# A change to a kernel

A Trainium2 kernel in raw Bass. Each change is traced through the code before it is run; then its result is given, and at the end why.

## The inputs

From the reference program:

~~~python
D_MODEL = 1024
BATCH = 1
SEQ = 256
DEPTH = 2
GRID_W = 64
CTX_LEN = 256
N_MIXERS = 3
N_MOD = 9
FFN_DIM = 2816
EPS = 1e-6
HYENA_ORDER = 2
HYENA_SHORT_K = 3
HYENA_EMB = 33
HYENA_BANDS = (HYENA_EMB - 1) // 2
HYENA_FILTER_HIDDEN = 64
HYENA_FAST_DECAY = 0.3
HYENA_SLOW_DECAY = 1.5
HYENA_DECAY_TARGET = 1e-2
SSM_INNER = 2 * D_MODEL
SSM_HEAD_DIM = 64
SSM_HEADS = SSM_INNER // SSM_HEAD_DIM
SSM_GROUPS = 8
HEADS_PER_GROUP = SSM_HEADS // SSM_GROUPS
SSM_STATE = 128
SSM_CONV_K = 3
SSM_CHUNK = 128
SSM_BC_DIM = SSM_GROUPS * SSM_STATE
SSM_CONV_DIM = SSM_INNER + 2 * SSM_BC_DIM
SSM_IN_DIM = SSM_INNER + SSM_CONV_DIM + 2 * SSM_HEADS
MLA_HEADS = 16
MLA_NOPE = 64
MLA_ROPE = 32
MLA_V = 64
MLA_Q_RANK = 768
MLA_KV_RANK = 256
MLA_QK = MLA_NOPE + MLA_ROPE
MLA_SCALE = MLA_QK ** -0.5
MLA_DOWN = MLA_Q_RANK + MLA_KV_RANK + MLA_ROPE
ROPE_AXIS = MLA_ROPE // 2
ROPE_BASE = 10000.0
Q_BLOCK = 128
N_HYENA = (DEPTH + N_MIXERS - 1) // N_MIXERS
N_MLA = DEPTH // N_MIXERS
~~~

The reference program's inputs, by name, type and shape:

~~~text
x: float32 [1, 256, 1024]
c: float32 [1, 1024]
ctx: float32 [1, 256, 1024]
c_ctx: float32 [1024]
ada_w: float32 [2, 1024, 9216]
ada_b: float32 [2, 9216]
ffn_in: float32 [2, 2, 1024, 5632]
ffn_out: float32 [2, 2, 2816, 1024]
hy_in_w: float32 [1, 1024, 3072]
hy_in_b: float32 [1, 3072]
hy_conv_w: float32 [1, 3, 3072]
hy_conv_b: float32 [1, 3072]
hy_pos_w1: float32 [1, 33, 64]
hy_pos_b1: float32 [1, 64]
hy_freq: float32 [1, 64]
hy_pos_w2: float32 [1, 64, 64]
hy_pos_b2: float32 [1, 64]
hy_pos_w3: float32 [1, 64, 4096]
hy_bias: float32 [1, 2, 1024]
hy_out_w: float32 [1, 1024, 1024]
hy_out_b: float32 [1, 1024]
mb_in_w: float32 [1, 1024, 6208]
mb_conv_w: float32 [1, 3, 4096]
mb_conv_b: float32 [1, 4096]
mb_dt_bias: float32 [1, 2, 32]
mb_A_log: float32 [1, 2, 32]
mb_D: float32 [1, 32]
mb_norm_w: float32 [1, 2048]
mb_out_w: float32 [1, 2048, 1024]
mla_w_down: float32 [0, 1024, 1056]
mla_q_norm: float32 [0, 768]
mla_w_uq: float32 [0, 768, 1536]
mla_kv_norm: float32 [0, 256]
mla_w_ukv: float32 [0, 256, 2048]
mla_w_o: float32 [0, 1024, 1024]
final_norm_w: float32 [1024]
~~~

## The kernel

This version passes the check below. Parts that the changes do not touch are left out, as marked.

~~~python
from contextlib import ExitStack, contextmanager
import concourse.bass as bass
from concourse import mybir
F32 = mybir.dt.float32
F32R = mybir.dt.float32r
ALU = mybir.AluOpType
ACT = mybir.ActivationFunctionType
AX = mybir.AxisListType
P = 128
D = 1024
DT = D // P
L = 256
NT = 2 * L
# ... lines 14 to 32 left out
class Ada:
    def __init__(self, plan, loads):
        self.load = plan["load"]
        plan["load"] += loads
        self.end = plan["load"]
def ada_place(tile):
    m = tile + FIRST_M
    return m // MODT, m % MODT
V_ADA = 0
# ... lines 42 to 56 stand in the diff
PI_DOWN = 3.1415925
class Chain:
    def __init__(self, eng, sem):
        self.eng, self.sem, self.base, self.n = eng, sem, 0, 0
    def mark(self, ins):
        ins.then_inc(self.sem, 1)
        self.n += 1
    def sync(self):
        self.eng.wait_ge(self.sem, self.base + self.n)
    def __call__(self, ins):
        self.mark(ins)
# ... lines 68 to 86 left out
        self.w, self.raw, self.q, self.h = plan["w"], plan["w"], plan["q"], plan["h"]
        self.gate, self.conv, self.zf, self.norm = plan["gate"], plan["conv"], plan["zf"], plan["norm"]
        for name, add in (("w", w), ("q", q), ("h", h), ("gate", gate),
                          ("conv", conv), ("zf", zf), ("norm", norm)):
            plan[name] += add
def build(nc, t, out, kscr, afscr, cscr):
    plan = dict(w=0, q=0, h=0, gate=1, conv=3, zf=3, norm=0)
    P0 = Place(plan, q=16, h=DT)
    ffn_in, ffn_out, norms = {}, {}, {}
# ... lines 96 to 101 left out
        ffn_in[key] = Place(plan, w=FT, q=FT, gate=FT)
        ffn_out[key] = Place(plan, w=2 * DT, h=DT)
# ... lines 104 to 110 left out
    HYDFT = Place(plan, w=2)
# ... lines 112 to 125 left out
    with ExitStack() as ctx:
        top = [16512]
        def at(name, shape, dt, offset):
            return nc.alloc_sbuf_tensor_at(name, shape, dt, offset=offset)
# ... lines 130 to 139 left out
        def sem(name):
            return ctx.enter_context(nc.semaphore(name))
        KB = 1024
# ... lines 143 to 151 left out
        big = room(88 * KB)
# ... lines 153 to 155 left out
        hyu = at("hyu", [P, 24, NT], F32, big + 40 * KB)
        kst = [at(f"kst{i}", [P, 5, 512], F32, big + 10 * i * KB) for i in range(2)]
        dft = at("dft", [P, 1280], F32, big + 20 * KB)
# ... lines 159 to 166 left out
        decay = at("decay", [P, 2, D], F32, big + 56 * KB)
# ... lines 168 to 179 left out
        raw = [sb(f"raw{i}", [CW]) for i in range(2)]
# ... lines 181 to 185 left out
        prod = [at(f"prod{i}", [P, 4, 512], F32, o_w + (8 + 16 * i) * KB) for i in range(2)]
        assert HYDFT.w % 2 == 0
        o = [o_w]
        def core(name, cols, parts=P):
# ... lines 190 to 199 left out
        mask = core("mask", [3, P])
        btok = at("btok", [P, 2, D], F32, o_w)
        tt = [sb(f"tt{i}", [NT]) for i in range(4)]
        o_tt = o_w + 32 * KB
        dts = at("dts", [P, 8, L], F32, o_tt)
        cb0 = at("cb0", [P, D], F32, o_tt + 4 * KB)
        pp = [sb(f"pp{i}", [NT]) for i in range(2)]
        csx = tt[0:2] + pp + [at(f"csx{i}", [P, 2 * L], F32, o_raw + (MBOUT.w + 1) % 2 * 8 * KB + 2 * i * KB)
# ... lines 208 to 214 stand in the diff
        ada_rawf = [at(f"ada_rawf{i}", [P, D], F32, big + (40 + 44 * i) * KB) for i in range(2)]
        ada_rawo = [at(f"ada_rawo{i}", [P, D], F32, o_xl + 4 * i * KB) for i in range(2)]
        ada_rawx = [at(f"ada_rawx{i}", [P, D], F32, big + (56 + 4 * i) * KB) for i in range(2)]
        ada_rawh = [at(f"ada_rawh{i}", [P, D], F32, big + 4 * i * KB) for i in range(2)]
# ... lines 219 to 221 left out
        vecs = sb("vecs", [V_ALL])
        mods = [sb(f"mods{i}", [MODT, 2]) for i in range(2)]
        small = sb("small", [129])
# ... lines 225 to 230 left out
        ident = small[:, 0:P]
        mask0 = small[:, P:P + 1]
        banks = [ctx.enter_context(nc.psum_tensor(f"banks{i}", [P, 2, 512], F32)) for i in range(4)]
        bank = [banks[i // 2][:, i % 2, :] for i in range(8)]
        raw_in = [sem(f"raw_in{i}") for i in range(2)]
# ... lines 236 to 245 left out
        s_dft = sem("s_dft")
# ... lines 247 to 253 left out
        p_ready = sem("p_ready")
# ... lines 255 to 269 left out
        dve_own = sem("dve_own")
# ... lines 271 to 292 left out
        y_hi = sem("y_hi")
        y_lo = sem("y_lo")
        vt_t = sem("vt_t")
# ... lines 296 to 303 stand in the diff
        cv_silu = sem("cv_silu")
        dt_v = sem("dt_v")
        dt_e = sem("dt_e")
# ... lines 307 to 357 left out
        def _(sp):
            def load(r, src, k, n):
                slot = r % 2
                dst = raw[slot][:, 0:k * n].rearrange("p (k n) -> p k n", n=n)
                sp.dma_start(dst, src).then_inc(raw_in[slot], 16)
# ... lines 363 to 376 left out
            def c_load(which, dst):
                sp.dma_start(dst[:], cscr[which].partition_broadcast(P)).then_inc(cb_in, 16)
            def ada_stream(pl, count, src, k, n, ada_pl, loads, pieces, every, bases):
                begin(pl)
                for j in range(count):
# ... lines 382 to 386 left out
                    if j == 1:
                        if pl.w:
                            sp.wait_ge(w_used, pl.w)
                        else:
                            sp.wait_ge(fil_mm, 16)
                            sp.wait_ge(p_ready, 16)
# ... lines 393 to 400 left out
            def ffn_out_src(view):
                return lambda m, half: view[:, half * 11:half * 11 + 11, ds(m * P, P)]
            def ffn_stream(key, view_in, view_out):
# ... lines 404 to 408 left out
                ada_stream(ffn_in[key], FT, ffn_in_src(view_in), 8, 256, ada_in_ffn[key], IN_LOADS, ada_rawf, 2, bases_in)
                ada_stream(ffn_out[key], 2 * DT, ffn_out_src(view_out), 11, P, ada_out_ffn[key], OUT_LOADS, ada_rawo, 2,
                           lambda: c_load(1, cb1o))
            def ffn_out_stream(pl, view):
                stream(pl, 2 * DT, ffn_out_src(view), 11, P)
            sp.dma_start(small[:], t["c_small"]).then_inc(s_cst, 16)
            for d in range(2):
# ... lines 416 to 422 stand in the diff
                    sp.dma_start(hT[:], rows(t["x_t"])).then_inc(s_x, 16)
                sp.dma_start(ada_k[k][:], t["ada_first"][k * P:k * P + P, :]).then_inc(k_in[k], 16)
            def one_base(key):
                sp.wait_ge(rms_bc, norms[key].norm + 1)
                c_load(1, cb1)
# ... lines 428 to 435 stand in the diff
                    sp.wait_ge(raw_in[1], 16 * ((HYDFT.raw + 1) // 2 + 1))
                if j >= 2:
                    sp.wait_ge(w_lo, HYOUT.w - 1 + j)
                load(HYOUT.raw + j, hyo_v[:, :, j * 256:j * 256 + 256], 8, 256)
# ... lines 440 to 443 left out
            load(DTP.raw, mbi_v[:, :, MB_IN - P:MB_IN], 8, P)
            for j in range(4):
                sp.wait_ge(w_lo, CP.w - 1 + j)
                load(CP.raw + j, mbi_v[:, :, INNER + 3072 + j * 256:INNER + 3328 + j * 256], 8, 256)
            for j in range(8):
                sp.wait_ge(w_lo, ZP.w - 1 + j)
                load(ZP.raw + j, mbi_v[:, :, j * 256:j * 256 + 256], 8, 256)
# ... lines 451 to 480 left out
        def _(act):
            def split_hi(n, cols, r_slot, r_uses, w_free):
                act.wait_ge(raw_in[r_slot], r_uses * 16)
                if w_free is not None and w_free > 0:
                    act.wait_ge(w_used, w_free)
                return act.activation(wh[n % 2][:, 0:cols], raw[r_slot][:, 0:cols], ACT.Copy).then_inc(w_hi, 1)
# ... lines 487 to 490 left out
            def hi_tile(q, uses, dst, src=None):
                act.wait_ge(p_ready, uses)
                act.activation(dst, src if src is not None else pp[q % 2][:, :], ACT.Copy).then_inc(p_hi, 1)
# ... lines 494 to 499 left out
            def norm_hi(key, layer, k0, n, w):
# ... lines 501 to 503 left out
                for k in range(DT):
                    act.wait_ge(p_ready, pl.q + k + 1)
# ... lines 506 to 514 left out
            def ffn(key, layer, k0, ada, after, n=NT):
                pi, po = ffn_in[key], ffn_out[key]
# ... lines 517 to 522 left out
                def pair(i, last):
                    act.wait_ge(w_used, i * 2 + (pi.w + 1))
                    act.wait_ge(p_ready, i * 2 + pi.q)
                    if n == L:
                        for u in range(2):
                            act.activation(tt[2 + u][:, 0:n], bank[u][:, n:2 * n], ACT.Copy).then_inc(half_in, 1)
# ... lines 529 to 535 left out
                        act.wait_ge(w_used, i * 2 + (pi.w + 2))
                        for u in range(2):
                            act.activation(acc[:, u * n:u * n + n], bank[2 + u][:, n:2 * n], ACT.Copy).then_inc(half_in, 1)
# ... lines 539 to 552 left out
                act.wait_ge(p_ready, pi.q + FT)
# ... lines 554 to 580 left out
            act.dma_start(vecs[:], t["vec_cols"]).then_inc(s_vec, 16)
# ... lines 582 to 589 left out
            act.activation(rs[:, 17:18], eps[:], ACT.Copy).then_inc(z_free, 3)
            act.activation(rs[:, 18:19], eps[:], ACT.Copy).then_inc(cv_silu, 2)
# ... lines 592 to 594 left out
            act.wait_ge(s_dft, 32)
            act.activation(dfh[:], dft[:], ACT.Copy).then_inc(dft_hi, 1)
# ... lines 597 to 652 left out
            def turned_hi(conv, j0, j1):
                for j in range(j0, j1):
                    act.wait_ge(vt_t, conv * 8 + j + 1)
                    act.activation(xh[:, TURN[j], :], bank[turn_bank(conv, j)][:], ACT.Copy).then_inc(vt_hi, 1)
            def hy_in_pair(i, last):
                for u in range(2):
                    if i == 2 and u == 0:
                        act.dma_start(par[64:128, 0:1], t["mb_dt_bias"][0].rearrange("d (h o) -> (d h) o", o=1)).then_inc(s_par, 16)
                        act.dma_start(par[64:128, 1:2], t["mb_A_log"][0].rearrange("d (h o) -> (d h) o", o=1)).then_inc(s_par, 16)
# ... lines 662 to 665 left out
                    if last and u == 1:
                        act.wait_ge(ada_av, 2 * ADA_HY.end)
                        act.dma_start(ksb[:], kscr).then_inc(spec_ld, 16)
                        act.wait_ge(raw_in[HYDFT.raw % 2], 16 * (HYDFT.raw // 2 + 1))
                        act.wait_ge(w_used, HYDFT.w - 1)
                        act.activation(wh[0][:, 0:1024], raw[0][:, 0:1024], ACT.Copy).then_inc(w_hi, 2)
# ... lines 672 to 674 left out
                    if last and u == 1:
                        turned_hi(0, 0, 2)
                    for s in range(2):
                        m = 2 * HY_ORDER[2 * i + u] + s
                        act.wait_ge(hy_ready, i * 4 + u * 2 + s + 1)
                        act.activation(tt[s][:], bank[2 * u + s][:], ACT.Identity,
# ... lines 681 to 692 stand in the diff
                if j:
                    split_hi(HYOUT.w + j, CW, r % 2, r // 2 + 1, HYOUT.w + j - 1)
                if j:
# ... lines 696 to 699 left out
            pl = ffn_in["01"]
            split_hi(pl.w, CW, pl.raw % 2, pl.raw // 2 + 1, pl.w - 1)
            ffn("01", 0, 6, True, ffn_in["10"])
# ... lines 703 to 705 left out
            def conv_chunk(pl, j, split, dst, n, t0):
                u, first = j % 2, pl.conv - 3
                act.wait_ge(w_used, pl.w + j + 1)
                for s in range(2):
                    m = j * 2 + s
                    act.wait_ge(cv_silu, first + m + 1)
                    act.activation(tt[t0 + s][:, 0:n], bank[2 * u + s][:, 0:n], ACT.Identity,
                                   bias=vecs[:, V_MB_CB + first + m:V_MB_CB + first + m + 1],
                                   scale=vecs[:, V_MB_CW + CONVT + first + m:V_MB_CW + CONVT + first + m + 1]).then_inc(cv_in, 1)
# ... lines 715 to 751 left out
            for b in range(4):
                act.wait_ge(tb_mm, b + 1)
                if b == 0:
                    act.dma_start(mask[:].rearrange("p a n -> p (a n)"), t["c_mask"]).then_inc(s_mask, 16)
                act.activation(btok[:, b // 2, (b % 2) * 512:(b % 2) * 512 + 512], bank[6 + b % 2][:],
                               ACT.Copy).then_inc(tb_out, 1)
            for g in range(GROUPS):
                act.wait_ge(st_mm, g + 1)
                act.activation(ssb[:, :, g * 256:g * 256 + 256], bank[4 + g % 2][:].rearrange("p (a n) -> p a n", a=2),
                               ACT.Copy).then_inc(st_out, 1)
# ... lines 762 to 768 left out
            def d_x(g):
                act.wait_ge(tr_mm, 8 + 2 * (g // 2) + 2)
                for m in (2 * g, 2 * g + 1):
                    act.activation(xb[:, 0, m, :], xb[:, 0, m, :], ACT.Copy, scale=dcol[:, m:m + 1]).then_inc(dx_done, 1)
# ... lines 773 to 790 left out
            act.wait_ge(raw_in[MBOUT.raw % 2], 16 * (MBOUT.raw // 2 + 1))
            act.activation(mwh[:], raw[MBOUT.raw % 2][:], ACT.Copy).then_inc(w_hi, 1)
# ... lines 793 to 799 left out
            for g in range(GROUPS):
                act.wait_ge(p_ready, MBN.q + g + 1)
                act.activation(ynh[:, 2 * g:2 * g + 2, :].rearrange("p a n -> p (a n)"), ppn[g % 4][:],
                               ACT.Copy).then_inc(p_hi, 1)
# ... lines 804 to 815 left out
        def _(dve):
            own = Chain(dve, dve_own)
            def split_lo(n_slot, count, cols, r_slot):
                dve.wait_ge(w_hi, count)
                dve.tensor_tensor(wl[n_slot][:, 0:cols], raw[r_slot][:, 0:cols],
                                  wh[n_slot][:, 0:cols].bitcast(F32), ALU.subtract).then_inc(w_lo, 1)
            def next_lo(pl, i, u, per, cols=CW):
                split_lo((pl.w + u + 1) % 2, i * per + (pl.w + u + 2), cols, (pl.raw + u + 1) % 2)
            def ada_weigh(n, pieces, c_ctx, bases, free=3):
                if bases:
                    dve.wait_ge(cb_in, 16 * bases)
                for i in range(2):
                    layer, m = ada_place(2 * n + i)
                    dve.wait_ge(ada_in[i], 16 * (n + 1))
                    half = 0.5 if m // DT in (2, 8) else 1.0
# ... lines 831 to 848 left out
            def norm(key, layer, k0, w, n=NT):
# ... lines 850 to 857 left out
                def second_lo():
                    dve.wait_ge(w_hi, w.w + 2)
                    dve.tensor_tensor(wl[second][:], raw[(w.raw + 1) % 2][:], wh[second][:].bitcast(F32),
                                      ALU.subtract).then_inc(w_lo, 1)
                def scaled(k):
                    if key in SCALED:
                        dve.wait_ge(xs_done, SCALED[key] * DT + k + 1)
                        dve.tensor_tensor(xt[:, k, :], xs[:, k, :], bank[7][:], ALU.mult).then_inc(p_ready, 1)
                        return
                    for g in range(n // L):
                        tok = slice(g * L, g * L + L)
                        ins = dve.scalar_tensor_tensor(xt[:, k, tok], hT[:, k, tok], m[:, DT * (k0 + 1) + k, g:g + 1],
                                                       bank[7][:, tok], ALU.mult, ALU.mult)
                    ins.then_inc(p_ready, 1)
                def low(k):
                    dve.wait_ge(p_hi, pl.q + k + 1)
                    for g in range(n // L):
                        tok = slice(g * L, g * L + L)
# ... lines 876 to 892 left out
            def ffn(key, layer, k0, ada, after, n=NT):
                norm(key, layer, k0, ffn_in[key], n)
                pi, po = ffn_in[key], ffn_out[key]
                def gate_lo(i):
                    for u in range(2):
                        dve.wait_ge(p_hi, i * 2 + (pi.q + u + 1))
                        dve.tensor_tensor(gl[:, i * 2 + u, 0:n], pp[(pi.q + u) % 2][:, 0:n],
                                          gh[:, i * 2 + u, 0:n].bitcast(F32), ALU.subtract).then_inc(p_lo, 1)
                def pair(i, last):
# ... lines 902 to 909 left out
                    if n == L:
                        dve.wait_ge(w_used, i * 2 + (pi.w + 1))
                        for u in range(2):
                            dve.wait_ge(half_in, i * 4 + u + 1)
                            dve.tensor_tensor(tt[2 + u][:, 0:n], tt[2 + u][:, 0:n], bank[u][:, 0:n], ALU.add).then_inc(half_sum, 1)
# ... lines 915 to 918 left out
                    dve.wait_ge(w_used, i * 2 + (pi.w + 2))
# ... lines 920 to 925 left out
                    for u in range(2):
                        dve.wait_ge(gate_ready, i * 2 + (pi.gate + u + 1))
                        pp_free(i * 2 + (pi.q + u))
                        dve.tensor_tensor(pp[(pi.q + u) % 2][:, 0:n], tt[u][:, 0:n],
                                          acc[:, u * n:u * n + n] if n == L else bank[2 + u][:, 0:n],
                                          ALU.mult).then_inc(p_ready, 1)
# ... lines 932 to 948 left out
            def take_mods():
# ... lines 950 to 952 left out
                dve.tensor_tensor(mods[0][:, 0:2 * DT, :].rearrange("p (g s) c -> p s g c", s=4),
                                  bank[7][:].rearrange("p (s g c) -> p s g c", s=4, g=4)[:, :, :, 0:2],
                                  vecs[:, V_ADA:V_ADA + 2 * DT].rearrange("p (g s) -> p s g", s=4).unsqueeze(3)
                                  .to_broadcast([P, 4, 4, 2]), ALU.add).then_inc(mods_out, 1)
# ... lines 957 to 968 left out
            def hidden(layer):
# ... lines 970 to 977 left out
                for part in TWO_PI:
                    own(dve.scalar_tensor_tensor(arg, cyc, -part, arg, ALU.mult, ALU.add))
# ... lines 980 to 984 left out
            for layer in range(2):
                rows_ = vecs[:, V_ADA + MODT * layer:V_ADA + MODT * layer + MODT].rearrange("p (i k) -> p i k", k=DT)
                own.mark(dve.tensor_scalar(rows_[:, 1:9:3, :], rows_[:, 1:9:3, :], 1.0, None, ALU.add))
                own.mark(dve.tensor_scalar(rows_[:, 2:9:6, :], rows_[:, 2:9:6, :], 0.5, None, ALU.mult))
# ... lines 989 to 991 left out
            dve.tensor_scalar(hsm[:, 2, :], hsm[:, 4, :], rs[:, 22:23], None, ALU.mult).then_inc(hid_odd, 1)
            def filter_tap(q):
                unit, n = q // 4, q % 4 // 2
# ... lines 995 to 1002 stand in the diff
                if unit > 1 and j == 0:
                    dve.wait_ge(spec_mm, 5 * (unit - 1))
                dve.tensor_tensor(fel[unit % 2][:, j % 2, j // 2, :], tapv[q % 4][:],
                                  feh[unit % 2][:, j % 2, j // 2, :].bitcast(F32), ALU.subtract).then_inc(p_lo, 1)
            dve.wait_ge(s_w3, 48)
            for q0, q1 in ((0, 8), (8, 12), (12, 16)):
                for q in range(q0, q1):
                    filter_tap(q)
                    if q == 1:
                        dve.wait_ge(dft_hi, 1)
                        dve.tensor_tensor(dfl[:], dft[:], dfh[:].bitcast(F32), ALU.subtract).then_inc(dft_lo, 1)
# ... lines 1014 to 1018 left out
            open_lo(ffn_in["00"])
# ... lines 1020 to 1023 left out
            def turned_lo(conv, j0, j1):
                for j in range(j0, j1):
                    b = TURN[j]
                    dve.wait_ge(vt_hi, conv * 8 + j + 1)
                    dve.tensor_tensor(xl[:, b, :], bank[turn_bank(conv, j)][:], xh[:, b, :].bitcast(F32),
                                      ALU.subtract).then_inc(vt_lo, 1)
            def hy_in_pair(i, last):
                for u in range(2):
                    if last and u == 1:
                        dve.wait_ge(w_hi, HYDFT.w + 2)
                        dve.tensor_tensor(wl[0][:, 0:1024], raw[0][:, 0:1024], wh[0][:, 0:1024].bitcast(F32),
                                          ALU.subtract).then_inc(w_lo, 2)
# ... lines 1036 to 1041 left out
                    for s in range(2):
                        m = 2 * HY_ORDER[2 * i + u] + s
                        src = tt[s][:].rearrange("p (a n) -> p a n", a=2)
                        dst = hyu[:, m, :].rearrange("p (a n) -> p a n", a=2)
# ... lines 1046 to 1051 left out
                        dve.scalar_tensor_tensor(dst[:, :, 0:L - 1], src[:, :, 1:L], tap(2), dst[:, :, 0:L - 1],
                                                 ALU.mult, ALU.add).then_inc(hy_ready, 1)
# ... lines 1054 to 1058 left out
            def spectrum(conv, unit):
                x = conv * 4 + unit
                for o, n in enumerate(HALVES):
                    ft = n % 2
                    a, b_ = (ft, 2 + ft) if n < 2 else (2 + ft, 4 if ft == 0 else ft)
                    dve.wait_ge(fwd_mm, 2 * x + o // 2 + 1)
                    c0 = x * 4 + o
                    if c0 >= 2:
                        dve.wait_ge(y_sum, c0 - 1)
                    w0, w1 = tt[2 * (o % 2)], tt[2 * (o % 2) + 1]
# ... lines 1069 to 1101 stand in the diff
                for um in range(2):
                    m = (j - 1) * 2 + um
                    if m == 6:
                        dve.wait_ge(hy_half, 1)
                    else:
                        dve.wait_ge(w_used, HYOUT.w + j)
                    for w in range(2):
                        own.mark(dve.tensor_scalar(
                            tt[2 + um][:, w * L:w * L + L], bank[(j - 1) % 2 * 2 + um][:, w * L:w * L + L],
                            vecs[:, V_HY_OUT_B + m:V_HY_OUT_B + m + 1], mods[0][:, 5 * DT + m, w:w + 1],
                            ALU.add, ALU.mult))
                    own.sync()
                    dve.tensor_tensor(hT[:, m, :], hT[:, m, :], tt[2 + um][:], ALU.add).then_inc(h_done, 1)
            open_lo(ffn_in["01"])
            ffn("01", 0, 6, True, ffn_in["10"])
            ffn("10", 1, 0, True, XB)
            norm("mb", 1, 3, XB)
            def taps(pl, i, u, s, n, t0):
                m = i * 4 + (u * 2 + s)
                first = pl.conv - 3
                src = bank[2 * u + s][:, 0:n].rearrange("p (a n) -> p a n", n=L)
                dst = tt[t0 + s][:, 0:n].rearrange("p (a n) -> p a n", n=L)
# ... lines 1124 to 1127 left out
                dve.scalar_tensor_tensor(dst[:, :, 0:L - 1], src[:, :, 1:L], tap(2), dst[:, :, 0:L - 1],
                                         ALU.mult, ALU.add).then_inc(conv_free, 1)
# ... lines 1130 to 1187 left out
            dve.tensor_tensor(dts[b, 3, :], rs[b, cx], pp[0][b, cx], ALU.subtract).then_inc(dt_v, 1)
# ... lines 1189 to 1202 left out
            def token_major(x):
                c, T = x % 8 // 2, x % 2
# ... lines 1205 to 1222 left out
            def exponents(h):
# ... lines 1224 to 1229 left out
                dve.scalar_tensor_tensor(d_[:, P:2 * P], af[:, 0, P:L], tkd[:, 1, h:h + 1], af[:, 1, P:L],
                                         ALU.add, ALU.min).then_inc(d_done, 1)
# ... lines 1232 to 1269 left out
            def normed(g):
# ... lines 1271 to 1278 left out
                ins.then_inc(p_ready, 1)
# ... lines 1280 to 1282 left out
            dve.tensor_tensor(wl[MBOUT.w % 2][:], raw[r][:], mwh[:].bitcast(F32), ALU.subtract).then_inc(w_lo, 1)
# ... lines 1284 to 1303 left out
        def _(pool):
            def lo_tile(q, uses, dst, hi):
                pool.wait_ge(p_hi, uses)
                n = dst.shape[-1]
                pool.tensor_tensor(dst, pp[q % 2][:, 0:n], hi.bitcast(F32), ALU.subtract).then_inc(p_lo, 1)
# ... lines 1309 to 1313 left out
            def add_square(pl, i, um, n):
                pool.wait_ge(sq_done, i * 2 + (pl.h + um + 1))
                pool.wait_ge(acc_done, i * 2 + (pl.h + um))
                pool.tensor_tensor(acc[:, 0:n], acc[:, 0:n], tt[um][:, 0:n], ALU.add).then_inc(acc_done, 1)
            def add_squares(pl, zeroed, n=NT):
                pool.wait_ge(acc_zero, zeroed)
                if pl.h == 0:
                    for i in range(DT // 2):
                        for um in range(2 if i < DT // 2 - 1 else 1):
# ... lines 1323 to 1325 left out
                            pool.tensor_tensor(acc[:, 0:n], acc[:, 0:n], tt[um][:, 0:n], ALU.add).then_inc(acc_done, 1)
# ... lines 1327 to 1330 left out
            def ffn(key, zeroed, n=NT):
                pi = ffn_in[key]
                pool.wait_ge(p_lo, pi.q + FT)
                clear(key, 2 * ada_in_ffn[key].end if key in ada_in_ffn else 0)
                add_squares(ffn_out[key], zeroed, n)
            pool.memset(acc[:], 0.0).then_inc(acc_zero, 1)
            add_squares(P0, 1)
            ffn("00", 2)
# ... lines 1339 to 1349 stand in the diff
            add_squares(HYOUT, 3)
            ffn("01", 4)
            ffn("10", 5)
# ... lines 1353 to 1359 left out
            for g in range(GROUPS):
                pool.wait_ge(p_hi, MBN.q + g + 1)
                pool.tensor_tensor(ynl[:, 2 * g:2 * g + 2, :].rearrange("p a n -> p (a n)"), ppn[g % 4][:],
                                   ynh[:, 2 * g:2 * g + 2, :].rearrange("p a n -> p (a n)").bitcast(F32),
                                   ALU.subtract).then_inc(p_lo, 1)
# ... lines 1365 to 1367 left out
        def _(pe):
# ... lines 1369 to 1445 left out
            def ffn(key, n=NT):
                if key != "00":
                    norm(key, n)
                pi, po = ffn_in[key], ffn_out[key]
                x0 = norms[key].q
                def pair(i):
                    if i == 0:
                        pe.wait_ge(gate_ready, pi.gate)
                        first_pair(pi, x0, n)
                    for u in range(2 if i else 0):
                        pe.wait_ge(w_lo, i * 2 + (pi.w + u + 1))
                        if u == 0:
                            pe.wait_ge(gate_ready, i * 2 + pi.gate)
                        else:
                            pe.wait_ge(p_ready, i * 2 + pi.q)
# ... lines 1461 to 1463 left out
                def mpair(i, last):
                    for um in range(2):
                        pe.wait_ge(h_done, i * 2 + (po.h + um - 1))
                        for half in range(2):
# ... lines 1468 to 1470 left out
                            if u == 0:
                                pe.wait_ge(p_lo, pi.q + FT - 2)
                            for kk in range(11):
                                k = half * 11 + kk
                                if k == FT - 2 and um == 0:
                                    pe.wait_ge(p_lo, pi.q + FT)
# ... lines 1477 to 1494 left out
            def filters(unit):
                c = unit // 2 * D + unit % 2 * 512
                for j in range(4):
                    if unit:
                        pe.wait_ge(p_ready, unit * 4 + j - 3)
# ... lines 1500 to 1502 left out
            def spectra(unit, k0, k1):
                for kt in range(k0, k1):
# ... lines 1505 to 1508 left out
                    for k in range(2):
                        pe.wait_ge(p_lo, unit * 4 + 2 * k + eo + 1)
                        lo = k * 512 + kt * P if kt < 4 else 1024 + k * P
                        dst, x_hi, x_lo = bank[4 + x % 2][:], feh[unit % 2][:, eo, k, :], fel[unit % 2][:, eo, k, :]
# ... lines 1513 to 1557 left out
                    two_tiles((HYIN.w + u) % 2, 2 * u, norms["hy"].q)
            for i in range(6):
                hy_pair(i, i == 5)
            def turn(conv, j0, j1):
# ... lines 1562 to 1568 stand in the diff
                        pe.wait_ge(vt_lo, j - 3)
                    for c in range(4):
                        ins = pe.transpose(bank[turn_bank(conv, j)][:, c * P:c * P + P],
                                           hyu[:, (0 if conv else 16) + (b % 2) * 4 + c, (b // 2) * P:(b // 2) * P + P], ident)
                    ins.then_inc(vt_t, 1)
            def transform(conv, unit):
                x = conv * 4 + unit
                seg, half = unit // 2, unit % 2
                for o, ft in enumerate(HALVES):
                    if x and o % 2 == 0:
                        pe.wait_ge(cm_mul, 4 * x - 2 + o)
                    elif x == 0 and o:
                        pe.wait_ge(z_free, HYIN.zf + 21 + ft)
                    for k in range(2):
                        b = (2 * seg + k) * 2 + half
                        pe.wait_ge(vt_lo, conv * 8 + 2 * unit + k + 1)
# ... lines 1585 to 1605 stand in the diff
            pe.wait_ge(w_lo, HYDFT.w + 2)
            pe.wait_ge(z_free, HYIN.zf + 22)
            for conv in range(2):
                transform(conv, 0)
                turn(conv, 4, 8)
                if conv == 0:
# ... lines 1612 to 1624 stand in the diff
                pe.wait_ge(w_lo, HYOUT.w + j + 1)
                if j > 1:
                    pe.wait_ge(h_done, HYOUT.h + 2 * j - 2)
# ... lines 1628 to 1680 left out
            def turn_x(x):
                seg, c4, T = 1 - x // 8, x % 8 // 2, x % 2
# ... lines 1683 to 1799 left out
            for j in range(2, DT):
                pe.wait_ge(w_lo, MBOUT.w + j + 1)
                pe.wait_ge(h_done, MBOUT.h + j - 1)
                for k in range(IT):
                    ins = mm3(bank[4 + j % 2][:, 0:L], (MBOUT.w + j) % 2, k * P, ynh[:, k, :], ynl[:, k, :], k == 0, k == IT - 1)
# ... lines 1805 to 1811 stand in the diff
    n = 2 * L
    f32 = np.float32
    tok = np.arange(L)
    ang = 2 * math.pi * ((tok[:, None] * np.arange(L)[None, :]) % n) / n
    alt = np.where(tok % 2, -1.0, 1.0)
    cos, sin = np.cos(ang), -np.sin(ang)
    im = sin.copy()
    im[:, 0] = alt
# ... lines 1820 to 1832 stand in the diff
    a = (f32(2.0 * math.pi / L) * tok.astype(f32)[:, None] * bands[None, :]).astype(f32)
    z = np.concatenate([tl[:, None], np.cos(a), -np.sin(a)], 1)
    deltas = np.abs(np.linspace(math.log(1e-2) / 1.5, math.log(1e-2) / 0.3, D, dtype=f32))
    dec = np.exp(-tl[:, None] * deltas[None, :]).reshape(2, P, D).transpose(1, 0, 2).reshape(P, 2 * D)
    small = np.concatenate([np.eye(P), np.ones((P, 1))], 1)
    small[0, P] = 0
    s, tt_ = np.arange(P)[:, None], np.arange(P)[None, :]
    f = np.where(tt_ >= s, 1.0, 0.0)
# ... lines 1841 to 1847 stand in the diff
    vec = np.concatenate([np.reshape(a[n], (-1, P)) for n in VEC_ROWS], 0).T
    c = np.concatenate([np.reshape(a[n], (DT, P)) for n in ("c", "c_ctx")], 0)
    w = a["ada_w"]
    rest = np.concatenate([w[0][:, 2 * D:].T, w[1].T], 0)
    pos = np.zeros((P, HPK), np.float32)
    pos[0:33, 0:256] = _constants()["c_z"]
    for h in range(2):
        pos[0:33, 256 + 64 * h:320 + 64 * h] = a["hy_pos_w1"][0]
        pos[0:64, 384 + 64 * h:448 + 64 * h] = a["hy_pos_w2"][0]
        for n, name in enumerate(("hy_pos_b1", "hy_freq", "hy_pos_b2")):
            pos[64 * h:64 * h + 64, 512 + n] = a[name][0]
    return {k: np.ascontiguousarray(v) for k, v in dict(
        x_t=x, vec_cols=vec, c_rows=c, c_cols=c.T, ada_first=w[0][:, :2 * D], ada_rest=rest, hy_pos=pos).items()}
# ... lines 1861 to 1879 left out
~~~

## The check

Each version is built for the chip and then run in the instruction-level simulator with its race detector on. The run must end, and the outputs must be finite and agree with the reference within bounds. A version can fail by a data race, a semaphore race, a deadlock, NaN or inf, wrong values, a read of memory that it has not written, or a refusal by the build. The simulator fills memory that was never written with NaN and refuses most reads of bytes that still belong to an earlier tile.

## Change 1, to the kernel above

~~~diff
--- before.py
+++ after.py
@@ -42,15 +42,14 @@
 V_HY_IN_B = 144
 V_HY_CW = 168
 V_HY_CB = 240
-V_HY_BIAS = 264
-V_HY_OUT_B = 280
-V_MB_CW = 288
-V_MB_CB = 384
-V_MB_NORM = 416
-V_FINAL = 432
-V_ALL = 440
+V_HY_OUT_B = 264
+V_MB_CW = 272
+V_MB_CB = 368
+V_MB_NORM = 400
+V_FINAL = 416
+V_ALL = 424
 HPK = 256 + 128 + 128 + 3
-VEC_ROWS = ("ada_b", "hy_in_b", "hy_conv_w", "hy_conv_b", "hy_bias", "hy_out_b", "mb_conv_w", "mb_conv_b",
+VEC_ROWS = ("ada_b", "hy_in_b", "hy_conv_w", "hy_conv_b", "hy_out_b", "mb_conv_w", "mb_conv_b",
             "mb_norm_w", "final_norm_w")
 TWO_PI = (6.28125, 0.0019350051879882812, 3.019916050561733e-07)
 ROUND = 12582912.0
@@ -208,7 +207,10 @@
                              for i in range(4)]
         tapv = pp + tt[2:4]
         ppn = pp + tt[0:2]
-        inverse = at("inverse", [P, 4, L], F32, o_tt + 8 * KB)
+        inverse = at("inverse", [P, 4, P], F32, o_tt + 8 * KB)
+        mirror = [at(f"mirror{i}", [P, 4, L], F32, big + (72 + 4 * i) * KB) for i in range(2)]
+        odd = [at(f"odd{i}", [P, 4, P], F32, big + (80 + 2 * i) * KB) for i in range(2)]
+        brow = [at(f"brow{i}", [1, n], F32, big + o * KB) for i, (n, o) in enumerate(((1024, 51), (768, 85), (256, 55)))]
         o_acc = top[0]
         acc = sb("acc", [NT])
         rs = sb("rs", [NT])
@@ -296,8 +298,12 @@
         vt_hi = sem("vt_hi")
         vt_lo = sem("vt_lo")
         fwd_mm = sem("fwd_mm")
+        s_brow = sem("s_brow")
         cm_mul = sem("cm_mul")
         y_sum = sem("y_sum")
+        odd_mm = sem("odd_mm")
+        odd_out = sem("odd_out")
+        mirrored = sem("mirrored")
         inv_mm = sem("inv_mm")
         inv_out = sem("inv_out")
         cv_in = sem("cv_in")
@@ -416,7 +422,9 @@
                 sp.dma_start(w3[64 * d:64 * d + 64, :].rearrange("p (o j) -> p o j", o=2),
                              t["hy_pos_w3"][0].rearrange("p (o e j) -> p o e j", o=2, e=2)[:, :, d, :]).then_inc(s_w3, 16)
             sp.dma_start(decay[:], t["c_decay"].rearrange("p (a n) -> p a n", a=2)).then_inc(s_w3, 16)
-            sp.dma_start(dft[:, 0:1024], t["c_dft1"][:, 0:1024]).then_inc(s_dft, 16)
+            for i, (c, a, b) in enumerate(((0, 0, 1024), (1, 0, 768), (1, 768, 1024))):
+                sp.dma_start(brow[i][:], t["hy_bias"][0, c:c + 1, a:b]).then_inc(s_brow, 16)
+            sp.dma_start(dft[:, 0:1024], t["c_dft1"]).then_inc(s_dft, 16)
             sp.dma_start(dft[:, 1024:1280], t["c_dft2"]).then_inc(s_dft, 16)
             for k in range(DT):
                 if k == 2:
@@ -428,8 +436,8 @@
             ffn_stream("00", ffi_v[0][0], ffo_v[0][0])
             ada_stream(HYIN, 12, lambda i, u: hyi_v[:, :, ds(HY_ORDER[2 * i + u] * 256, 256)], 8, 256, ADA_HY, HY_LOADS, ada_rawh, 2, lambda: one_base("hy"))
             begin(HYDFT)
-            load(HYDFT.raw, t["c_dft1"][:, 0:1024].rearrange("p (k n) -> p k n", n=256), 4, 256)
-            sp.dma_start(inverse[:].rearrange("p a n -> p (a n)"), t["c_dft1"][:, 1024:2048]).then_inc(raw_in[1], 16)
+            load(HYDFT.raw, t["c_dfc"].rearrange("p (k n) -> p k n", n=256), 4, 256)
+            sp.dma_start(inverse[:].rearrange("p a n -> p (a n)"), t["c_inv"]).then_inc(raw_in[1], 16)
             begin(HYOUT)
             for j in range(4):
                 if j == 1:
@@ -681,12 +689,28 @@
                                        bias=vecs[:, V_HY_IN_B + m:V_HY_IN_B + m + 1]).then_inc(z_free, 1)
             for i in range(6):
                 hy_in_pair(i, i == 5)
+            def odd_part(y):
+                act.wait_ge(odd_mm, y + 1)
+                if y >= 2:
+                    act.wait_ge(mirrored, y - 1)
+                act.activation(odd[y % 2][:].rearrange("p a n -> p (a n)"), bank[5][:], ACT.Copy).then_inc(odd_out, 1)
             turned_hi(0, 2, 8)
-            turned_hi(1, 0, 8)
+            for y in range(3):
+                odd_part(y)
+            turned_hi(1, 0, 2)
+            odd_part(3)
+            turned_hi(1, 2, 8)
+            for y in range(4, 7):
+                odd_part(y)
             act.wait_ge(fwd_mm, 16)
             split_hi(HYOUT.w, CW, HYOUT.raw % 2, HYOUT.raw // 2 + 1, None)
+            act.wait_ge(mirrored, 6)
+            for h in range(2):
+                act.wait_ge(odd_mm, 8 + h)
+                act.activation(odd[1][:, 2 * h:2 * h + 2, :].rearrange("p a n -> p (a n)"), bank[5 + 2 * h][:, 0:L],
+                               ACT.Copy).then_inc(odd_out, 1)
             for k in range(DT):
-                act.wait_ge(inv_out, 24 + k + 1)
+                act.wait_ge(inv_out, 7 if k < 4 else 8 + (k - 4) // 2)
                 act.activation(xh[:, k, :], hyu[:, 8 + k, :], ACT.Copy).then_inc(y_hi, 1)
             for j in range(4):
                 r = HYOUT.raw + j
@@ -995,8 +1019,21 @@
                 dve.wait_ge(fil_mm, q + 1)
                 if q >= 4:
                     dve.wait_ge(p_lo, q - 3)
-                dve.tensor_tensor(tapv[q % 4][:], bank[q % 4][:], decay[:, n, unit % 2 * 512:unit % 2 * 512 + 512],
-                                  ALU.mult).then_inc(p_ready, 1)
+                ins = dve.tensor_tensor(tapv[q % 4][:], bank[q % 4][:], decay[:, n, unit % 2 * 512:unit % 2 * 512 + 512],
+                                        ALU.mult)
+                if q % 4 == 0:
+                    own(ins)
+                    if q == 0:
+                        dve.wait_ge(s_brow, 48)
+                    at0 = tapv[0][0:1, :]
+                    if unit < 3:
+                        row = brow[unit // 2][:, unit % 2 * 512:unit % 2 * 512 + 512]
+                        ins = dve.tensor_tensor(at0, at0, row, ALU.add)
+                    else:
+                        own.mark(dve.tensor_tensor(at0[:, 0:256], at0[:, 0:256], brow[1][:, 512:768], ALU.add))
+                        ins = dve.tensor_tensor(at0[:, 256:512], at0[:, 256:512], brow[2][:], ALU.add)
+                        own.sync()
+                ins.then_inc(p_ready, 1)
             def filter_lo(q):
                 dve.wait_ge(p_hi, q + 1)
                 unit, j = q // 4, q % 4
@@ -1069,33 +1106,36 @@
                     own.mark(dve.tensor_tensor(w0[:], bank[ft][:], ksb[:, 2 * conv + unit % 2, a, :], ALU.mult))
                     dve.tensor_tensor(w1[:], bank[2 + ft][:], ksb[:, 2 * conv + unit % 2, b_, :],
                                       ALU.mult).then_inc(cm_mul, 1)
-            def convolved(conv, unit, c0, c1):
-                y = conv * 4 + unit
-                seg, half = unit // 2, unit % 2
-                for c in range(c0, c1):
-                    ch = half * 4 + c
-                    tok = slice(seg * L, seg * L + L)
-                    src = hyu[:, (16 if conv == 0 else 0) + ch, tok]
-                    if c % 2 == 0:
-                        dve.wait_ge(inv_mm, 2 * y + c // 2 + 1)
-                    own(dve.scalar_tensor_tensor(src, src, vecs[:, V_HY_BIAS + 8 * conv + ch:V_HY_BIAS + 8 * conv + ch + 1],
-                                                 bank[4 + c // 2][:, (c % 2) * L:(c % 2) * L + L], ALU.mult, ALU.add))
-                    dst = hyu[:, (0 if conv == 0 else 8) + ch, tok]
-                    dve.tensor_tensor(dst, dst, src, ALU.mult).then_inc(inv_out, 1)
+            def mirrored_part(y, c0, c1):
+                dve.wait_ge(odd_out, y + c0 // 2 + 1)
+                if y >= 2 and c0 == 0:
+                    dve.wait_ge(inv_out, y - 1)
+                dve.wait_ge(inv_mm, y + c0 // 2 + 1)
+                even = bank[4 + c0][:, 0:P * (c1 - c0)].rearrange("p (c n) -> p c n", n=P)
+                o = odd[y % 2][:, c0:c1, :]
+                own.mark(dve.tensor_tensor(mirror[y % 2][:, c0:c1, 0:P], even, o, ALU.add))
+                return dve.tensor_tensor(mirror[y % 2][:, c0:c1, L - 1:P - 1:-1], even, o, ALU.subtract)
+            def mirrored_out(y):
+                mirrored_part(y, 0, 4).then_inc(mirrored, 1)
+            def gated_rows(seg, half, c0, c1):
+                return hyu[:, 8 + 4 * half + c0:8 + 4 * half + c1, seg * L:seg * L + L]
             for conv in range(2):
                 spectrum(conv, 0)
                 turned_lo(conv, 4, 8)
                 for unit in range(1, 4):
                     spectrum(conv, unit)
-                    convolved(conv, unit - 1, 0, 4)
+                    mirrored_out(4 * conv + unit - 1)
                 if conv == 0:
                     turned_lo(1, 0, 2)
-                    convolved(0, 3, 0, 2)
+                    mirrored_out(3)
                     turned_lo(1, 2, 4)
-                    convolved(0, 3, 2, 4)
-                    dve.wait_ge(inv_out, 16)
+            dve.wait_ge(mirrored, 7)
+            dve.tensor_tensor(gated_rows(1, 0, 0, 4), gated_rows(1, 0, 0, 4), mirror[0][:], ALU.mult).then_inc(inv_out, 1)
             split_lo(HYOUT.w % 2, HYOUT.w + 1, CW, HYOUT.raw % 2)
-            convolved(1, 3, 0, 4)
+            for c in (0, 2):
+                own(mirrored_part(7, c, c + 2))
+                x = gated_rows(1, 1, c, c + 2)
+                dve.tensor_tensor(x, x, mirror[1][:, c:c + 2, :], ALU.mult).then_inc(inv_out, 1)
             for j in range(1, 5):
                 if j < 4:
                     split_lo((HYOUT.w + j) % 2, HYOUT.w + j + 1, CW, (HYOUT.raw + j) % 2)
@@ -1339,11 +1379,17 @@
             clear("hy", 2 * ADA_HY.end)
             for x in range(8):
                 if x > 1:
-                    pool.wait_ge(inv_mm, 2 * x - 2)
+                    pool.wait_ge(inv_mm, x - 1)
                 for o, n in enumerate(HALVES):
                     pool.wait_ge(cm_mul, x * 4 + o + 1)
                     pool.tensor_tensor(prod[x % 2][:, n, :], tt[2 * (o % 2)][:], tt[2 * (o % 2) + 1][:],
                                        ALU.subtract if n < 2 else ALU.add).then_inc(y_sum, 1)
+                if 1 <= x <= 6:
+                    y = x - 1
+                    pool.wait_ge(mirrored, y + 1)
+                    row = 8 * (y // 4) + 4 * (y % 2)
+                    z = hyu[:, row:row + 4, y % 4 // 2 * L:y % 4 // 2 * L + L]
+                    pool.tensor_tensor(z, z, mirror[y % 2][:], ALU.mult).then_inc(inv_out, 1)
             for k in range(DT):
                 pool.wait_ge(y_hi, k + 1)
                 pool.tensor_tensor(xl[:, k, :], hyu[:, 8 + k, :], xh[:, k, :].bitcast(F32), ALU.subtract).then_inc(y_lo, 1)
@@ -1562,7 +1608,7 @@
                 for j in range(j0, j1):
                     x, b = conv * 8 + j, TURN[j]
                     if conv:
-                        pe.wait_ge(inv_out, 4 * (j // 2) + 4 if j < 4 else 16)
+                        pe.wait_ge(inv_out, j // 2 + 1 if j < 4 else 4)
                         if j >= 2:
                             pe.wait_ge(vt_lo, 8 + j - (1 if j < 4 else 3))
                     elif j >= 4:
@@ -1585,21 +1631,19 @@
                         ins = mm3(bank[ft][:], 0, k * 512 + ft * P, xh[:, b, :], xl[:, b, :], k == 0, k == 1)
                     if o % 2:
                         ins.then_inc(fwd_mm, 1)
-            def back(conv, unit, c0, c1):
-                y = conv * 4 + unit
+            def back(y):
                 pe.wait_ge(y_sum, 4 * y + 4)
-                for c in range(c0, c1):
-                    if c % 2 == 0:
-                        if unit:
-                            pe.wait_ge(inv_out, 4 * (y - 1) + c + 2)
-                        else:
-                            pe.wait_ge(vt_lo, conv * 8 + 8)
-                    dst = bank[4 + c // 2][:, (c % 2) * L:(c % 2) * L + L]
-                    for ft in range(4):
-                        ins = pe.matmul(dst, prod[y % 2][:, ft, c * P:c * P + P], inverse[:, ft, :],
-                                        start=ft == 0, stop=ft == 3)
-                    if c % 2:
-                        ins.then_inc(inv_mm, 1)
+                if y:
+                    pe.wait_ge(mirrored, y)
+                if y % 4 == 0:
+                    pe.wait_ge(vt_lo, 2 * y + 8)
+                for c0, c1 in ((0, 2), (2, 4)) if y == 7 else ((0, 4),):
+                    for b, ft0 in ((5 + c0, 2), (4 + c0, 0)):
+                        for c in range(c0, c1):
+                            for ft in (ft0, ft0 + 1):
+                                ins = pe.matmul(bank[b][:, (c - c0) * P:(c - c0) * P + P], prod[y % 2][:, ft, c * P:c * P + P],
+                                                inverse[:, ft, :], start=ft == ft0, stop=ft == ft0 + 1)
+                        ins.then_inc(odd_mm if ft0 else inv_mm, 1)
             pe.wait_ge(hy_ready, 2 + 8)
             pe.wait_ge(ada_av, 2 * ADA_HY.end)
             turn(0, 0, 4)
@@ -1612,13 +1656,12 @@
                     pe.wait_ge(raw_in[1], 16 * ((HYDFT.raw + 1) // 2 + 1))
                 for unit in range(1, 4):
                     transform(conv, unit)
-                    back(conv, unit - 1, 0, 4)
+                    back(4 * conv + unit - 1)
                 if conv == 0:
                     turn(1, 0, 2)
-                    back(0, 3, 0, 2)
+                    back(3)
                     turn(1, 2, 4)
-                    back(0, 3, 2, 4)
-            back(1, 3, 0, 4)
+            back(7)
             pe.wait_ge(cm_mul, 32)
             pe.matmul(bank[0][:, 0:1], ones[:], ones[:, 0:1], start=True, stop=True).then_inc(w_used, 2)
             for j in range(4):
@@ -1805,7 +1848,7 @@
                 ins.then_inc(w_used, 1)
             ffn("11", n=L)
             norm("fin", L)
-_INS = ['ffn_in', 'ffn_out', 'hy_in_w', 'hy_pos_w3', 'hy_out_w', 'mb_in_w', 'mb_dt_bias', 'mb_A_log', 'mb_D', 'mb_out_w']
+_INS = ['ffn_in', 'ffn_out', 'hy_in_w', 'hy_pos_w3', 'hy_bias', 'hy_out_w', 'mb_in_w', 'mb_dt_bias', 'mb_A_log', 'mb_D', 'mb_out_w']
 def _constants():
     import math
     import numpy as np
@@ -1820,13 +1863,14 @@
     cos2 = cos.copy()
     cos2[:, 0] = alt
     fwd = np.concatenate([cos, im], 1)
-    inv_re = 2 * cos.T / n
-    inv_re[0] /= 2
-    inv_im = 2 * sin.T / n
-    inv_im[0] = alt / n
-    inv = np.concatenate([inv_re, inv_im], 0)
-    dft1 = np.concatenate([fwd.reshape(2, P, 512).transpose(1, 0, 2).reshape(P, 1024),
-                           inv.reshape(4, P, L).transpose(1, 0, 2).reshape(P, 1024)], 1)
+    dft1 = fwd.reshape(2, P, 512).transpose(1, 0, 2).reshape(P, 1024)
+    mid = math.pi * ((2 * tok[:, None] - (L - 1)) * np.arange(L)[None, :] % (2 * n)) / n
+    mid_im = -np.sin(mid)
+    mid_im[:, 0] = -np.sin(math.pi * ((2 * tok - (L - 1)) * L % (2 * n)) / n)
+    dfc = np.concatenate([np.cos(mid), mid_im], 1).reshape(2, P, 512).transpose(1, 0, 2).reshape(P, 1024)
+    weight = np.where(np.arange(L) == 0, 1.0, 2.0)[:, None] / n
+    inv = np.concatenate([np.cos(mid[0:P]).T * weight, mid_im[0:P].T * weight], 0)
+    inv = inv.reshape(4, P, P).transpose(1, 0, 2).reshape(P, 512)
     dft2 = cos2[:, 0:P].reshape(2, P, P).transpose(1, 0, 2).reshape(P, 256)
     tl = np.linspace(0.0, 1.0, L, dtype=f32)
     bands = np.linspace(1e-4, 15, 16, dtype=f32)
@@ -1841,7 +1885,7 @@
     b = np.where(tt_ <= s, 1.0, 0.0)
     mask = np.concatenate([f, b, f], 1)
     return {k: np.ascontiguousarray(v, dtype=f32) for k, v in
-            dict(c_dft1=dft1, c_dft2=dft2, c_z=z.T, c_decay=dec, c_small=small, c_mask=mask).items()}
+            dict(c_dft1=dft1, c_dft2=dft2, c_dfc=dfc, c_inv=inv, c_z=z.T, c_decay=dec, c_small=small, c_mask=mask).items()}
 def _layouts(a):
     import numpy as np
     x = np.concatenate([a["x"][0].T, a["ctx"][0].T], 1)
~~~

### Trace

1. Hunks in order.
- `V_HY_BIAS` leaves `vecs`; later offsets drop by 16, `V_ALL` 424.
- `inverse` becomes [P,4,128]; new `mirror`, `odd` and one-partition `brow` inside `big`.
- New semaphores `s_brow`, `odd_mm`, `odd_out`, `mirrored`.
- SP: three `brow` loads; `c_dfc` into `raw`, `c_inv` into `inverse`.
- ACT: `odd_part` copies bank 5 (last: banks 5, 7) to `odd`; `inv_out` waits recounted.
- DVE: `filter_tap` adds the bias to partition 0 of `tapv[0]`; `convolved` replaced by `mirrored_part`, reading banks 4, 6.
- Pool: `inv_mm` recounted; multiplies `hyu` by `mirror`.
- PE: `turn` recounted; `back(y)` writes banks 5, 4 (7, 6 for y=7).
- Host: `hy_bias` input, new constants.

2. Offsets. `hy_bias` held 16 columns (264 to 280): 280→264, 288→272, 384→368, 416→400, 432→416, 440→424. All agree with the shortened `VEC_ROWS`.

3. Placement, KiB from `big`. `mirror` 72–76, 76–80; `odd` 80–82, 82–84; `hyu` is 24×512×4 = 48, so 40–88, 2 per row. `mirror` and `odd` alias rows 16–21. `brow0` 51–55, `brow1` 85–88, `brow2` 55–56. `decay` is 56–64, `ada_rawx` 56–64, `ada_rawf` 40–44 and 84–88. Does `brow1` meet `ada_rawf[1]`? That stream starts at `j == 1` behind `sp.wait_ge(p_ready, 16)`, and the last `brow1` read (q=12) lies before DVE's sixteenth `p_ready`. Tensors of lines 159–166 and 168–179 are left out.

4. Are rows 16–21 dead when first overwritten? `turn(0, ·)` reads rows 16–23; the old second reader `convolved` is gone. ACT's `odd_part(0)` follows `turned_hi(0, 2, 8)`, which waits `vt_t >= 8`; DVE's `mirrored_out(0)` follows `turned_lo(0, 4, 8)` with `vt_hi >= 8`. Both writes come after the last transpose.

5. `filter_tap`, q=0: `own(ins)` marks; the rest of `Chain.__call__` is left out, and the removed `convolved` used it before a dependent read. `s_brow >= 48` covers all three DMAs. Rows by unit: 0 `brow0[0:512]`, 1 `brow0[512:1024]`, 2 `brow1[0:512]`, 3 `brow1[512:768]` plus `brow2`, matching `c = unit // 2 * D + unit % 2 * 512`. Both inputs start at partition 0, so the same-quadrant rule of the Trainium skill's "VectorE: DVE Perf Modes" holds. For q=12, `p_ready` sits on the second add while the first carries only `dve_own`; the halves are disjoint and DVE's queue is in order. Which tap partition 0 of q%4=0 holds (`filters`, `spectra`) is partly left out.

6. Counts. `back(0..6)` gives one `odd_mm` and one `inv_mm` each, `back(7)` two each: 9 and 9. ACT: seven `odd_part` plus two copies, `odd_out` 9. `mirrored` reaches 7. `inv_out`: Pool x=1..6 gives 1–6, DVE gives 7, 8, 9; ACT's waits are 7 (k<4), 8 (k=4,5), 9 (k=6,7). `mirrored_part(7,0,2)` waits 8 and 8, `(7,2,4)` waits 9 and 9, reading banks 4 and 6 as `back` wrote them.

7. Deadlock? PE `back(y)` needs `y_sum >= 4y+4`, `mirrored >= y`. Pool at x=1 finishes four products (needs `cm_mul` 8, from `transform(0,1)`, issued before `back(0)`), then waits `mirrored >= 1`; DVE's `mirrored_out(0)` follows `spectrum(0,1)` and needs only `back(0)` and `odd_part(0)`. At the seam: `turn(1,0,2)` needs `inv_out >= 1`, given at x=1. `back(3)` needs `mirrored >= 3`, given before `turned_lo(1,0,2)`. `turn(1,2,4)` needs `inv_out >= 2`. `turn(1,4,8)` needs 4, given at x=4 after `cm_mul` 20 (`spectrum(1,0)`, from `transform(1,0)`, issued earlier) and `mirrored >= 4`, already given. `mirrored_out(6)` needs `inv_out >= 5`, from x=5. No cycle forms.

8. Is `inv_out`, now fed by two engines, ambiguous? DVE's increment follows `dve.wait_ge(mirrored, 7)`; the highest value DVE has waited for is 5, in `mirrored_out(6)`. Pool's sixth increment comes at x=6 behind `mirrored >= 6`. DVE next appears after `spectrum(1,3)`, whose `y_sum >= c0 - 1` waits reach 30 (c0=31), a product of x=7, which Pool runs after its x=6 multiply in its queue. So DVE's seventh is issued after Pool's sixth multiply was followed by two counted Pool instructions. No wait names 6; waits for 5 and lower are passed before. The same chain covers `mirror[1]`: Pool's read at y=5 precedes the write in `mirrored_part(7,0,2)`, which also waits `inv_out >= 6`, and DVE's own 7 could not meet that without Pool's six being ahead. The order rests on Pool finishing in queue order; the Trainium skill's "GPSIMD Engine Reference" gives FIFO per core, each core on its own partitions, with completion needing all eight.

9. `odd` and `mirror` reuse. `odd_part(y)` waits `mirrored >= y-1`, the last reader of that slot; the final copies into `odd[1]` wait 6 (y=5). `mirrored` sits on the subtract, after the add. Pool's read waits `mirrored >= y+1`; the add carries only `dve_own`, ahead in the same in-order queue. `own(mirrored_part(7,…))` syncs both before the multiply; `mirror[0]` for y=6 has `wait_ge(mirrored, 7)`.

10. PSUM. Bank 5: PE's write in `back(y)` follows `mirrored >= y`, which implies `odd_out >= y`, so ACT's read is over. ACT reads 5 while PE writes 4, a different bank. In `back(7)`, ACT reads 5 at `odd_mm` 8 while PE writes 4, 7, 6; DVE reads 4 while PE writes 7, 6. Each 128-column group runs two matmuls start to stop before the next `start`, so cleared bits harm nothing. `turn_bank` is left out. If `turn(1,0,2)` used 4 or 5 it would need `back(2)`'s readers; the passing code had `back(0,3,0,2)` writing 4 before `turn(1,2,4)` and `back(0,3,2,4)` writing 5 after it, neither with a `vt_lo` wait, which points to 6 and 7. For j≥4 the `inv_out >= 4` wait implies `mirrored >= 4`, freeing 4 and 5; `back(4)` waits `vt_lo >= 16`, which also frees 6, 7 for `back(7)`.

11. HYOUT neighbours. Its matmuls write banks 0–3 per DVE's index `(j - 1) % 2 * 2 + um`; the `hy_half` bank is left out. ACT's write of `xh` behind `fwd_mm >= 16` is unchanged.

12. Values. `mid` = π(2t−255)f/512; token 255−t flips its sign, so cosine parts are even and sine parts odd: `mirror[t]` = even+odd, `mirror[255−t]` = even−odd, and slice `255:127:-1` has 128 elements. The shift is a phase applied forward and undone in `inv`. Nyquist: −sin(π(2t−255)/2) is ±1 alternating, odd under the mirror, placed in ft 2 with weight 1/n. A constant added at tap 0 adds bias×input, replacing the removed term. Pool rows: `8*(y//4) + 4*(y%2)`, segment `y%4//2`, equal to the old `dst`; y=6 is seg 1, half 0. A reversed output step is among the ±1 steps the vector page names.

13. Weighing. Counts, banks, aliasing and arithmetic close on printed lines. The riskiest new access is DVE's increment of `inv_out` next to Pool's sixth, closed by the `y_sum` wait in `spectrum(1,3)`; next are the `brow` placement against unprinted tensors and the unprinted tap layout. The forecast is a pass.

Verdict before the run: it passes the check (chance of passing: 66 in 100).

### Result

The version passed the check. It also gave the right result on a Trainium2 chip.

## Why change 1 passed

A near version failed with a data race:

~~~text
PsumBankConflict: PSUM bank conflict (core 0): DVE READ(banks2) and the earlier PE WRITE(banks2) both use PSUM bank 4, partitions 0-31, and nothing orders them: the earlier instruction is PE instruction #2742 and engine DVE is only synchronized with PE instructions through #2738.
Prior Instruction I-10049 :  PE Matmult out=[dt.float32@banks2_set+384:[[1024, 128], [1, 128]]] in=[dt.float32@inverse_125_set+128:[[512, 128], [1, 128]], dt.float32@prod1_96_set+896:[[2048, 128], [1, 128]]] start_tensor_calc=False stop_tensor_calc=True tile_size=(128, 128) tile_position=(0, 0)  update:S[inv_mm]++1
[cut]
~~~

From that version to this one:

~~~diff
--- before.py
+++ after.py
@@ -705,5 +705,9 @@
             act.wait_ge(fwd_mm, 16)
             split_hi(HYOUT.w, CW, HYOUT.raw % 2, HYOUT.raw // 2 + 1, None)
-            odd_part(7)
+            act.wait_ge(mirrored, 6)
+            for h in range(2):
+                act.wait_ge(odd_mm, 8 + h)
+                act.activation(odd[1][:, 2 * h:2 * h + 2, :].rearrange("p a n -> p (a n)"), bank[5 + 2 * h][:, 0:L],
+                               ACT.Copy).then_inc(odd_out, 1)
             for k in range(DT):
                 act.wait_ge(inv_out, 7 if k < 4 else 8 + (k - 4) // 2)
@@ -1104,10 +1108,9 @@
                                       ALU.mult).then_inc(cm_mul, 1)
             def mirrored_part(y, c0, c1):
-                if c0 == 0:
-                    dve.wait_ge(odd_out, y + 1)
-                    if y >= 2:
-                        dve.wait_ge(inv_out, y - 1)
+                dve.wait_ge(odd_out, y + c0 // 2 + 1)
+                if y >= 2 and c0 == 0:
+                    dve.wait_ge(inv_out, y - 1)
                 dve.wait_ge(inv_mm, y + c0 // 2 + 1)
-                even = bank[4][:].rearrange("p (c n) -> p c n", n=P)[:, c0:c1, :]
+                even = bank[4 + c0][:, 0:P * (c1 - c0)].rearrange("p (c n) -> p c n", n=P)
                 o = odd[y % 2][:, c0:c1, :]
                 own.mark(dve.tensor_tensor(mirror[y % 2][:, c0:c1, 0:P], even, o, ALU.add))
@@ -1635,12 +1638,11 @@
                 if y % 4 == 0:
                     pe.wait_ge(vt_lo, 2 * y + 8)
-                for b, ft0 in ((5, 2), (4, 0)):
-                    for c in range(4):
-                        for ft in (ft0, ft0 + 1):
-                            ins = pe.matmul(bank[b][:, c * P:c * P + P], prod[y % 2][:, ft, c * P:c * P + P],
-                                            inverse[:, ft, :], start=ft == ft0, stop=ft == ft0 + 1)
-                        if y == 7 and b == 4 and c == 1:
-                            ins.then_inc(inv_mm, 1)
-                    ins.then_inc(odd_mm if b == 5 else inv_mm, 1)
+                for c0, c1 in ((0, 2), (2, 4)) if y == 7 else ((0, 4),):
+                    for b, ft0 in ((5 + c0, 2), (4 + c0, 0)):
+                        for c in range(c0, c1):
+                            for ft in (ft0, ft0 + 1):
+                                ins = pe.matmul(bank[b][:, (c - c0) * P:(c - c0) * P + P], prod[y % 2][:, ft, c * P:c * P + P],
+                                                inverse[:, ft, :], start=ft == ft0, stop=ft == ft0 + 1)
+                        ins.then_inc(odd_mm if ft0 else inv_mm, 1)
             pe.wait_ge(hy_ready, 2 + 8)
             pe.wait_ge(ada_av, 2 * ADA_HY.end)
~~~

The tightest place is `back(7)`, whose result DVE takes in two halves while PE is still writing the second. It holds because each half has its own banks: `for b, ft0 in ((5 + c0, 2), (4 + c0, 0))` sends c=0,1 to banks 5 and 4 and c=2,3 to banks 7 and 6. DVE reads `bank[4 + c0]` behind `dve.wait_ge(inv_mm, y + c0 // 2 + 1)`, values 8 and 9, each posted by the last matmul into that bank.

The near version kept all four groups in bank 4 and posted an early `inv_mm` at `y == 7 and b == 4 and c == 1`. DVE then read columns 0 to 255 while four matmuls (c=2,3, two each) still wrote columns 256 to 511. The message agrees: synchronized through #2738, conflict with #2742, output at `+384`, which is c=3.

The rule is in the message and in the Trainium skill's "PSUM — Partial Sum Buffer": two engines on one bank and quadrant collide even on disjoint columns, with an error status and wrong reads. That near version on a chip: not run.

The trace in hindsight. Steps 6 and 10 decided it: the recounted waits 8 and 9, and "DVE reads 4 while PE writes 7, 6", which is the separation the near version lacked. Step 8 is false where it says "No wait names 6": `mirrored_part(7, 0, 2)` runs `dve.wait_ge(inv_out, y - 1)` with y=7, a wait for 6, as the same step notes a sentence later. Its conclusion stands, because `y_sum` counts 29 and 30 both belong to x=7 and follow Pool's sixth multiply, so DVE's increment is the seventh.

Steps 3 (tensors inside `big`), 5 (`Chain.__call__`, tap layout), 10 (`turn_bank`, inferred as 6 and 7) and 11 (`hy_half` bank) rested on left-out lines. The pass settles the `brow` placement, the tap layout, the reversed output slice and the shared `inv_out` for the checker; the chip run gave right values.

To carry over. When a change posts a semaphore part-way through a run of matmuls so that a reader can start early, check that the matmuls still to come write a different PSUM bank (or quadrant) from the one being read; disjoint columns of one bank are not enough.
